# A change to a kernel

A Trainium2 kernel in raw Bass. Each change is traced through the code before it is run; then its result is given, and at the end why.

## The inputs

From the reference program:

~~~python
D_MODEL = 1024
BATCH = 1
SEQ = 256
DEPTH = 2
N_MIXERS = 4
ALPHA = (2 * DEPTH) ** 0.25
BETA = (8 * DEPTH) ** -0.25
LN_EPS = 1e-5
ML_HEADS = 4
ML_DV = D_MODEL // ML_HEADS
ML_DK = ML_DV // 2
ML_CHUNK = 64
ML_IN = 2 * ML_HEADS * ML_DK + 2 * D_MODEL + 4 * ML_HEADS
GLA_HEADS = 4
GLA_DK = D_MODEL // 2 // GLA_HEADS
GLA_DV = D_MODEL // GLA_HEADS
GLA_RANK = 16
GLA_TAU = 16.0
GLA_CHUNK = 32
GLA_IN = 2 * GLA_HEADS * GLA_DK + 2 * D_MODEL + 2 * GLA_RANK
LRU_WIDTH = D_MODEL
LRU_BLOCKS = 4
LRU_BW = LRU_WIDTH // LRU_BLOCKS
CONV_WIDTH = 4
LRU_C = 8.0
LRU_IN = 2 * LRU_WIDTH
MLA_HEADS = 8
MLA_NOPE = 128
MLA_ROPE = 64
MLA_DV = 128
MLA_Q_RANK = 384
MLA_KV_RANK = 256
MLA_IN = MLA_Q_RANK + MLA_KV_RANK + MLA_ROPE
ROPE_THETA = 10000.0
Q_BLOCK = 128
N_EXPERTS = 16
EXPERT_FF = 1024
CAPACITY_FACTOR = 2
N_MLSTM = (DEPTH - 0 + N_MIXERS - 1) // N_MIXERS
N_GLA = (DEPTH - 1 + N_MIXERS - 1) // N_MIXERS
N_LRU = (DEPTH - 2 + N_MIXERS - 1) // N_MIXERS
DEPTH_2 = 1
def setup_inputs(seed=0):
    out = dict(first_inputs(seed))
    for name, value in second_inputs(seed + 1).items():
        if name != "x":
            out[name + "_2"] = value
    return out
def setup_inputs(seed=0):
    import zlib
    import numpy as np
    out = dict(_drawn_inputs(seed))
    spreads = {}
    factors = {'mlstm_norm_g': 8.0,
     'gla_gate_b': 5.401,
     'gla_norm_g': 8.0,
     'attn_norm_2': 7.44,
     'ffn_norm_2': 3.907,
     'conv_b_2': 3.917,
     'final_norm_2': 2.865}
    for name, (base, spread) in spreads.items():
        noise = np.random.default_rng([zlib.crc32(name.encode()), seed]).standard_normal(out[name].shape)
        drawn = base * np.exp(spread * noise) if base else spread * noise
        out[name] = __import__('jax').numpy.asarray(drawn.astype(out[name].dtype))
    for name, factor in factors.items():
        out[name] = (out[name] * factor).astype(out[name].dtype)
    return out
~~~

## The kernel

This version passes the check below. Parts that the changes do not touch are left out, as marked.

~~~python
import math
from contextlib import ExitStack
import numpy as np
import concourse.bass as bass
from concourse import mybir
ALU = mybir.AluOpType
ACT = mybir.ActivationFunctionType
AX = mybir.AxisListType
F32 = mybir.dt.float32
U8 = mybir.dt.uint8
P = 128
S = 256
TT = S // P
D = 1024
KC = D // P
# ... lines 16 to 20 left out
H = 4
DK = 128
DV = 256
VW = DV + 1
GLA_TAU = 16.0
RANK = 16
E = 16
# ... lines 28 to 30 left out
AH = 16
# ... lines 32 to 34 left out
FF = 2816
FB = FF // P
UPT = FF // S
# ... lines 38 to 40 left out
T_MLSTM = 0
T_MOE = [8, 112]
T_GLA = 104
T_QKV = 208
T_WO = 214
# ... lines 46 to 49 left out
WROW = 3 * P
# ... lines 51 to 58 left out
    slots, before, held = [], [], []
    last = {s: None for s in range(SLOTS)}
    for n in range(T_DOWN + N_DOWN):
        layer = next((i for i, base in enumerate(T_MOE) if base <= n < base + E * TPE), None)
# ... lines 63 to 80 left out
        last[key] = n
    return slots, before, held
SLOT_OF, TILE_BEFORE, HELD_SLOTS = ring_plan()
def constants():
    i = np.arange(P)
    ident = np.eye(P, dtype=np.float32)
    flip = ident[::-1].copy()
    after = np.where(i[:, None] > i[None, :], BIG, 0).astype(np.float32)
    before = np.where(i[:, None] < i[None, :], BIG, 0).astype(np.float32)
# ... lines 90 to 107 left out
def build_in(nc, t, out, ctx):
    def sem(name):
        return ctx.enter_context(nc.semaphore(name))
    def sbuf(name, cols, dt=F32):
        return ctx.enter_context(nc.sbuf_tensor(name, [P, cols], dt))
    ring = sbuf("weight_ring", SLOTS * TILE)
    consts = sbuf("consts", 4 * P + CAP + DEPTH * E)
    ident = consts[:, 0:P]
# ... lines 116 to 128 left out
    ng_t = sbuf("head_gain", D)
    small = sbuf("small", 256)
    room = sbuf("phase_room", ROOM)
    x_tok = x_tok_t[:, :].rearrange("p (t d) -> p t d", t=TT)
    acc = acc_t[:, :].rearrange("p (t d) -> p t d", t=TT)
# ... lines 134 to 143 left out
    stats = small[:, 0:48].rearrange("p (n s) -> p n s", s=6)
# ... lines 145 to 148 left out
    qT = qkT_t[:, 0:H * S]
    kT = qkT_t[:, H * S:2 * H * S]
    v_aug = v_t.rearrange("p (t h w) -> p t h w", t=TT, w=VW)
    gate = gate_t.rearrange("p (t d) -> p t d", t=TT)
    gates_all = gate_t[:, 0:S]
    row_soft = mix_t[0:H, 40:552]
    row_m = mix_t[0:H, 552:1064]
    row_b = mix_t[0:H, 1064:1576]
    row_a = gb_t[0:H, 0:512]
    row_max = gb_t[0:H, 512:1024]
    wgate_t = mix_t[:, 3240 - 144:3240]
    wgate = wgate_t[:, 0:128].rearrange("p (k n) -> p k n", k=KC)
    decay = mix_t[:, 1704:1704 + 2 * 2 * 384].rearrange("p (b d n) -> p b d n", b=2, d=2)
# ... lines 162 to 167 stand in the diff
    b_cum = b_t.rearrange("p (n s) -> p n s", s=S)
    q_diff_t = mix_t[:, 2048:3072]
    wglr = b_t[:, 0:KC * 2 * RANK].rearrange("p (k n) -> p k n", k=KC)
# ... lines 171 to 182 left out
    ROUNDS, FIRST_ROUND = (4, 6), 8
# ... lines 184 to 209 left out
    bias_flip = acc_t[:, :].rearrange("p (b h n) -> p b h n", b=2, h=4)
# ... lines 211 to 235 left out
    def right_block(i, odd, half):
        rows = min(4, FB - 4 * i)
# ... lines 238 to 253 stand in the diff
    def tokens_sum(u, x):
        if SUMS_OF[u] == 4:
# ... lines 256 to 262 left out
    def product_done(eng, u, x, k=HALF - 1):
        if x == 4 or (x == 5 and u in OUTPUTS):
            eng.wait_ge(tile_used, T_BLOCK[u] + (1 if x == 5 else 2))
# ... lines 266 to 268 left out
    PS = [ctx.enter_context(nc.psum_tensor(f"bank{i}", [P, 512], F32)) for i in range(8)]
    bias_dram = nc.dram_tensor("bias_rows_dram", (AH, WROW), F32, kind="Internal")
# ... lines 271 to 281 left out
    gain_landed = sem("gain_landed")
    router_landed = sem("router_landed")
    ones_ready = sem("ones_ready")
    masks_ready = sem("masks_ready")
    tokens_ready = sem("tokens_ready")
    tr_done = sem("tr_done")
    tr_act, tr_dve = sem("tr_act"), sem("tr_dve")
# ... lines 289 to 295 stand in the diff
    dve_seq, act_seq = sem("dve_seq"), sem("act_seq")
# ... lines 297 to 304 left out
    gate_scalars = sem("gate_scalars")
    mb_done, scores_done = sem("mb_done"), sem("scores_done")
    spread_done = sem("spread_done")
# ... lines 308 to 314 stand in the diff
    z_done, z_ready, z_soft = sem("z_done"), sem("z_ready"), sem("z_soft")
# ... lines 316 to 341 left out
    relb_done, relb_copied, relb_stored = sem("relb_done"), sem("relb_copied"), sem("relb_stored")
    bias_landed = [sem("bias_landed0"), sem("bias_landed1")]
    s_done, max_done, probs_exp = sem("s_done"), sem("max_done"), sem("probs_exp")
# ... lines 345 to 351 left out
    blocks_summed, out_done, out_taken = sem("blocks_summed"), sem("out_done"), sem("out_taken")
# ... lines 353 to 367 left out
    def landings(n):
        twice = range(T_UP, T_DOWN)
# ... lines 370 to 375 stand in the diff
        def link(self, ins):
# ... lines 377 to 384 left out
    U_X0, U_Y0, U_M0, U_X1, U_Y1, U_M1, U_ATT, U_FFN, U_OUT = range(9)
    def tokens_count(use, tt):
# ... lines 387 to 394 stand in the diff
            return TT * LAYER_NORMS[3] + 2 * tt + (1 if n == LAYER_NORMS[3] else 2)
# ... lines 396 to 398 left out
    block = ctx.enter_context(nc.Block())
    @block.sync
    def _(sp):
        def free(n):
            if TILE_BEFORE[n] == HELD:
                sp.wait_ge(o_copied, AH // 2)
            elif TILE_BEFORE[n] is not None:
                sp.wait_ge(tile_used, TILE_BEFORE[n] + 1)
                if TILE_BEFORE[n] in [T_BLOCK[u] for u in OUTPUTS]:
                    sp.wait_ge(weights_summed[4], HALF * (T_BLOCK.index(TILE_BEFORE[n]) + 1))
            elif SLOT_OF[n] >= SLOTS:
                sp.wait_ge(tokens_ready, tokens_count(U_Y0 if n < T_GLA else U_Y1, TT - 1))
        def load(n, src, dst=None):
            free(n)
            sp.dma_start(slot(n) if dst is None else dst, src).then_inc(landed[SLOT_OF[n]], 16)
# ... lines 414 to 422 left out
        def experts(layer):
            ws = [t[w][layer].rearrange("e (p r k) n -> e r p (k n)", p=P, k=4)
                  for w in ("moe_w_gate", "moe_w_up", "moe_w_down")]
            for i in range(E * TPE):
                e, c = divmod(i, TPE)
                n, src = T_MOE[layer] + i, ws[c // 2][e, c % 2]
# ... lines 429 to 435 left out
                else:
                    dst, src = (x.rearrange("p (k n) -> p k n", k=4) for x in (slot(n), src))
# ... lines 438 to 440 left out
        for tt in range(TT):
# ... lines 442 to 460 left out
        for layer in range(DEPTH):
# ... lines 462 to 487 left out
        for i in range(2 * TT):
            tt, c = i // 2, slice(512 * (i % 2), 512 * (i % 2 + 1))
            sp.wait_ge(final_rows, i + 1)
            sp.dma_start(out[0, tt * P:(tt + 1) * P, c], acc[:, tt, c]).then_inc(out_landed, 16)
        sp.wait_ge(out_landed, 16 * 2 * TT)
    @block.gpsimd
    def _(pool):
        def row(dst, src, s):
            pool.dma_start(dst, src.partition_broadcast(P)).then_inc(s, 16)
# ... lines 497 to 503 left out
        nc.gpsimd.memset(rms_eps, RMS_EPS).then_inc(ones_ready, 1)
        nc.gpsimd.memset(v_aug[:, :, :, DV:VW], 1.0).then_inc(ones_ready, 1)
        nc.gpsimd.memset(bias_rows[:, S:WROW], BIG).then_inc(ones_ready, 1)
# ... lines 507 to 509 left out
        row(ng_t[:, :], t["mlstm_norm_g"][0], gain_landed)
        pool.wait_ge(small_landed[2], 16)
        nc.gpsimd.tensor_copy(level_masks[:, :], masks_f32).then_inc(masks_ready, 1)
# ... lines 513 to 520 stand in the diff
                last = nc.gpsimd.tensor_tensor(gate[:, i, c], gate[:, i, c], ng_t[:, c], ALU.mult)
            last.then_inc(gate_ready, 1)
        def first_weight_sums(u):
            for j in range(2):
                arrived(pool, T_BLOCK[u] + j)
            for k in range(HALF):
                a, b = weight_block(u, 0, 1)[:, k], weight_block(u, 0, 0)[:, k]
                nc.gpsimd.tensor_tensor(a, a, b, ALU.subtract).then_inc(weights_summed[1], 1)
        def last_weight_sums(u):
            for x, second in ((3, 0), (4, 1)):
                for k in range(HALF):
                    product_done(pool, u, x - 2)
                    pool.wait_ge(weights_summed[2], HALF * u + k + 1)
                    a, b = weight_block(u, 1, 1)[:, k], weight_block(u, second, 0)[:, k]
                    nc.gpsimd.tensor_tensor(b, a, b, ALU.subtract).then_inc(weights_summed[x], 1)
        def moe_small(layer, u_moe):
# ... lines 537 to 540 left out
            rows = [t["ln_g"][layer, 1], t["ln_b"][layer, 1], t["attn_norm_2"][0]]
            for i in range(ROUNDS[layer] // 2):
                pool.dma_start(norm_blocks[8 * i:8 * i + 8], rows[i].rearrange("(n p) -> n p", p=P)
# ... lines 544 to 552 stand in the diff
        moe_small(0, U_M0)
        pool.wait_ge(tile_used, T_GLA)
# ... lines 555 to 571 left out
        for i in range(4 * N_LEVELS):
# ... lines 573 to 575 left out
            to = diffs[key][x]
# ... lines 577 to 587 left out
        for part in (1, 2):
            output_gate(1, part)
        first_weight_sums(O_GLA)
        pool.wait_ge(gla_out, 2 * TT)
        norm_rows(t["ln_g"][1, 0], t["ln_b"][1, 0])
# ... lines 593 to 607 stand in the diff
        for j in range(3):
            pool.dma_start(conv_rows[:, j], t["conv_w_2"][0, j].rearrange("(n p) -> n p", p=P)
                           ).then_inc(small_landed[4], 16)
        pool.dma_start(conv_rows[:, 3], t["conv_b_2"][0].rearrange("(n p) -> n p", p=P)
# ... lines 612 to 617 stand in the diff
        bias_of(3)
        last_weight_sums(V_ATT)
        for u in (O_ATT, *UPS):
            first_weight_sums(u)
            last_weight_sums(u)
    @block.tensor
    def _(pe):
        mm = nc.tensor.matmul
        turn = nc.tensor.transpose
        def keep_busy(n, bank, left=consts[:, 0:P], right=consts[:, 0:S]):
            for _ in range(n):
                mm(bank[:, 0:right.shape[-1]], left, right, start=True, stop=True, skip_group_check=True)
        def turn_only(src, use, i):
# ... lines 631 to 635 left out
            for k in range(KC):
# ... lines 637 to 639 left out
                if k % 4 == 3:
                    last.then_inc(tr_done, 1)
# ... lines 642 to 650 left out
        def transposes(src, use, between=0):
            for i in range(TT):
                turn_only(src, use, i)
                if i == 0:
                    keep_busy(between, PS[3])
# ... lines 656 to 662 stand in the diff
            tt = p % 2
            for k in chunks:
                last = mm(bank[:, :], xT[:, k, tt * P:(tt + 1) * P], w[:, k, :],
                          start=(k == 0), stop=(k == KC - 1), skip_group_check=True)
            if chunks[-1] < KC - 1:
# ... lines 668 to 676 stand in the diff
                4: (tokens_block(1, 1), 1, 0)}[x]
            made = {4: 4, 5: 1, 6: 2, 7: 3}
# ... lines 679 to 692 stand in the diff
                if u in TURNED:
                    for c in range(4):
                        last = mm(bank[:, c * P:(c + 1) * P], w[:, k, c * P:(c + 1) * P], left[:, k],
                                  start=(first and c == 0), stop=(k == HALF - 1), skip_group_check=True)
                else:
                    last = mm(bank[:, :], left[:, k], w[:, k], start=first, stop=(k == HALF - 1),
                              skip_group_check=True)
                if x == 3 or k == HALF - 1:
                    if x == 4:
                        last.then_inc(tile_used, 1 if u in OUTPUTS else 2)
                    else:
                        last.then_inc(tile_used if x == 5 and u in OUTPUTS else out_done, 1)
        def block_project(u, use=None, src=acc):
# ... lines 706 to 718 left out
        def mlstm():
# ... lines 720 to 734 left out
            mm(PS[7][0:AH, 0:S], rel_T, dist_hot, start=True, stop=True).then_inc(relb_done, 1)
# ... lines 736 to 753 left out
            for c in range(4):
                for k in range(KC):
                    last = mm(PS[2 + c // 2][:, (c % 2) * S:(c % 2 + 1) * S], w[:, k, c * P:(c + 1) * P], xT[:, k, :],
                              start=(k == 0), stop=(k == KC - 1))
# ... lines 758 to 783 stand in the diff
                for s in range(TT):
# ... lines 785 to 796 stand in the diff
                        srcs = range(tt + 1) if d == 0 else range(tt, TT)
                        for s in srcs:
                            c = ((0, 2)[s] + tt - s if d == 0 else (0, 1)[s] + tt) * P
# ... lines 800 to 823 stand in the diff
            turn_only(x_tok, U_X1, 0)
            turned_bank(U_X1, 0)
            block_product(V_GLA, 1)
# ... lines 827 to 839 left out
            turn(PS[5][:, 0:8], gate_b_rows, ident[0:8, 0:8]).then_inc(glr_done, 1)
# ... lines 841 to 847 left out
            pe.wait_ge(out_taken, 9 * V_GLA + 6)
            for x in (1, 2):
                block_product(QK_GLA, x)
            pe.wait_ge(out_taken, 9 * V_GLA + 9)
            for x in (3, 6, 5, 7, 4):
                block_product(QK_GLA, x)
            def fill(first, last):
                while first < last:
# ... lines 856 to 863 stand in the diff
            pe.wait_ge(out_taken, 9 * QK_GLA + 9)
# ... lines 865 to 897 left out
        def moe(layer, use):
# ... lines 899 to 935 left out
            for e in range(E):
# ... lines 937 to 980 left out
                if 0 <= e - FIRST_ROUND < ROUNDS[layer]:
                    blocks = 4 * ROUNDS[layer]
                    pe.wait_ge(blocks_landed, 8 * sum(ROUNDS[:layer + 1]))
                    for i in range(4):
                        pick = 4 * (e - FIRST_ROUND) + i
# ... lines 986 to 1090 left out
        def ffn():
# ... lines 1092 to 1134 left out
            pe.wait_ge(out_taken, 9 * UPS[-1] + 6)
# ... lines 1136 to 1138 left out
            pe.wait_ge(out_taken, 9 * (UPS[-1] + 1))
# ... lines 1140 to 1156 left out
    def _(act):
# ... lines 1158 to 1160 left out
        def copy_turned(use, tt):
            for b in ((0, 1), (2,))[tt]:
                act.wait_ge(tr_done, 4 * use + b + 1)
                half = 4 * (b % 2)
                f(xT[:, half:half + 4, tt * P:(tt + 1) * P], PS[b][:, :].rearrange("p (k n) -> p k n", k=4), ACT.Copy
                  ).then_inc(tr_act, 1)
# ... lines 1167 to 1181 stand in the diff
            c = slice(tt * heads, (tt + 1) * heads)
            act.wait_ge(var_ready, var_count(norm, tt))
            f(deviation[:, c], meanvar[:, c, 1], ACT.Sqrt, bias=ln_eps).then_inc(root_done, 1)
        def scale_heads(layer, tt):
            m = TT * layer + tt
# ... lines 1187 to 1193 stand in the diff
            f(small[:, 250:251], ones[:, 0:1], ACT.Exp)
# ... lines 1195 to 1197 left out
        def mlstm():
            copy_transposes(U_X0)
            act.wait_ge(tile_used, T_MLSTM + 1)
# ... lines 1201 to 1204 left out
            f(bias_rows[:, 0:S], PS[7][0:AH, 0:S], ACT.Copy, scale=-1.0).then_inc(relb_copied, 1)
            act.wait_ge(gates_done, 1)
            f(gates_all, PS[4][:, 0:S], ACT.Identity, bias=gate_bias).then_inc(gates_biased, 1)
            act.wait_ge(gates_split, 1)
            link(f(row_soft, PS[6][0:H, :], ACT.Abs))
            link(f(row_soft, row_soft, ACT.Exp, scale=-1.0))
            f(row_soft, row_soft, ACT.Ln, bias=1.0).then_inc(gate_soft, 1)
            act.wait_ge(tile_used, T_MLSTM + 2)
# ... lines 1213 to 1218 stand in the diff
            for h in range(H):
# ... lines 1220 to 1224 left out
                own = w.rearrange("p d (c n) -> p d c n", c=3)[:, :, 0:3:2, :]
# ... lines 1226 to 1241 stand in the diff
            copy_turned(U_M0, 0)
            root(LAYER_NORMS[0], 1)
            exp_ahead()
        def gla():
            copy_turned(U_X1, 1)
            act.wait_ge(glr_done, 1)
            f(glrT, PS[4][:, 0:S], ACT.Copy).then_inc(glr_copied, 1)
            act.wait_ge(glr_done, 2)
            f(gate_b_cols, PS[5][:, 0:8], ACT.Copy).then_inc(glr_copied, 1)
# ... lines 1251 to 1254 left out
            for i in range(4 * N_LEVELS):
# ... lines 1256 to 1258 left out
                    act.wait_ge(scaled_done, i - 3)
# ... lines 1260 to 1269 stand in the diff
                copy_turned(U_Y1, tt)
# ... lines 1271 to 1274 left out
        def moe(layer, use):
            copy_turned(use, 1)
            act.wait_ge(logits_part, layer + 1)
            f(part_t, PS[0][:, 0:S], ACT.Copy).then_inc(logits_copied, 1)
# ... lines 1279 to 1289 left out
            for e in range(E):
# ... lines 1291 to 1299 left out
                f(silu_g, PS[2][:, 0:S], ACT.Silu).then_inc(silu_done, 1)
                act.wait_ge(turned, n + 2)
                act.wait_ge(comb_done, 2 * n + 1)
                f(selT, PS[2][:, S:2 * S], ACT.Copy).then_inc(turned_copied, 1)
# ... lines 1304 to 1321 left out
        def attention():
# ... lines 1323 to 1331 left out
            def weigh(pair):
                for h in (2 * pair, 2 * pair + 1):
                    exps(h)
# ... lines 1335 to 1363 left out
        def ffn():
# ... lines 1365 to 1370 left out
            for s, i in enumerate(CONV_ORDER):
# ... lines 1372 to 1377 left out
                for c in range(4):
                    n = 2 * i + c % 2 + FB * (c // 2)
                    src = PS[c // 2][:, (c % 2) * S:(c % 2 + 1) * S] if s == 0 else pre[s % 2][:, c]
                    f(conv[:, s % 2, c], src, ACT.Identity, scale=conv_cols[:, 2, n:n + 1],
                      bias=conv_cols[:, 3, n:n + 1]).then_inc(taps_done, 1)
                if s % 2 == 0:
                    for done in range(max(s - 1, 0), s + 1):
                        act.wait_ge(conv_done, done + 1)
                        f(conv[:, done % 2, 0:2], conv[:, done % 2, 0:2], ACT.Silu).then_inc(ff_silu, 1)
# ... lines 1387 to 1407 left out
    def _(dve):
# ... lines 1409 to 1411 left out
        def copy_transposes(use):
            dve.wait_ge(tr_done, 4 * use + 4)
# ... lines 1414 to 1422 stand in the diff
            dve.wait_ge(root_done, root_count(HEAD_NORMS[layer], tt))
            v.reciprocal(inv_spread[:, n0:n0 + H], deviation[:, n0:n0 + H]).then_inc(heads_inv, 1)
# ... lines 1425 to 1431 stand in the diff
            for j in rest:
                last = v.bn_stats(stats[:, 2 * tt + j], halves[j])
# ... lines 1434 to 1456 left out
        def left_and_right_sums(u):
            v.tensor_tensor(tokens_sum(u, 1), tokens_block(1, 0), tokens_block(1, 1), ALU.add).then_inc(blocks_summed, 1)
            dve.wait_ge(blocks_summed, 4 * SUMS_OF[u] + 1)
            v.tensor_tensor(tokens_sum(u, 2), tokens_sum(u, 1), tokens_block(0, 0), ALU.subtract).then_inc(blocks_summed, 1)
            dve.wait_ge(blocks_summed, 4 * SUMS_OF[u] + 2)
# ... lines 1462 to 1464 left out
        def second_weight_sums(u):
            for k in range(HALF):
                dve.wait_ge(weights_summed[1], HALF * u + k + 1)
                product_done(dve, u, 3, k)
                a, b = weight_block(u, 1, 1)[:, k], weight_block(u, 0, 1)[:, k]
                v.tensor_tensor(a, a, b, ALU.subtract).then_inc(weights_summed[2], 1)
        def stream(tt, j):
            return x_tok[:, tt, j * 512:(j + 1) * 512]
        def add_product(u, number, x, tt, j, scale=None, op=ALU.add):
            product_done(dve, u, x)
            if number > 1:
                dve.wait_ge(out_taken, 9 * u + number - 1)
            bank = PS[BLOCK_BANKS[u][x]]
# ... lines 1478 to 1481 left out
            last.then_inc(out_taken, 1)
        def take_value(u, number, x, tt, j, op=ALU.add):
            product_done(dve, u, x)
            if number > 1:
                dve.wait_ge(out_taken, 9 * u + number - 1)
            bank, tokens, scale = PS[BLOCK_BANKS[u][x]][:, :], slice(tt * P, (tt + 1) * P), None
            if u == V_ATT:
                to = av[:, tt, 512 * j:512 * (j + 1)]
            elif u in TURNED:
                bank = bank.rearrange("p (c n) -> p c n", n=P)
                if u == QK_GLA:
                    to = (kT if j else qT).rearrange("p (c n) -> p c n", n=S)[:, :, tokens]
                    scale = None if j else DK ** -0.5
                elif u in (QK_LOW, QK_HIGH):
                    at = 8 * j + 4 * (u - QK_LOW)
                    to = aqk[:, at:at + 4, tokens]
                    if j == 0:
# ... lines 1499 to 1504 stand in the diff
                last = v.tensor_copy(to, bank) if scale is None else v.tensor_scalar(to, bank, scale, None, ALU.mult)
            elif scale is None:
                last = v.tensor_tensor(to, to, bank, op)
            else:
                last = v.scalar_tensor_tensor(to, bank, scale if op == ALU.add else -scale, to, ALU.mult, ALU.add)
            last.then_inc(out_taken, 1)
# ... lines 1511 to 1515 left out
        def middle_values(u):
            take_value(u, 4, 6, 0, 1)
            take_value(u, 5, 5, 0, 1)
            take_value(u, 6, 5, 1, 1, None)
            take_value(u, 7, 7, 1, 1)
            take_value(u, 8, 7, 1, 0, None)
        def last_values(u):
            take_value(u, 9, 4, 1, 0, ALU.subtract)
        def residual_norm(use, u):
# ... lines 1525 to 1530 left out
            dve.wait_ge(out_taken, 9 * u + 2)
# ... lines 1532 to 1542 left out
            dve.wait_ge(out_taken, 9 * u + 9)
            layer_norm(use, 1, [stream(1, 0), stream(1, 1)], (0,))
        def mlstm():
            v.memset(xT_t[:, 0:S], 0.0).then_inc(zeros_ready, 1)
            copy_transposes(U_X0)
            dve.wait_ge(tile_used, T_MLSTM + 1)
# ... lines 1549 to 1555 left out
            dve.wait_ge(ones_ready, 1)
# ... lines 1557 to 1567 left out
            v.tensor_tensor(row_m, row_b, row_max, ALU.add).then_inc(gate_rows, 1)
# ... lines 1569 to 1571 left out
            left_and_right_sums(V_MLSTM)
# ... lines 1573 to 1580 stand in the diff
                    dve.wait_ge(num_done, h - 1)
                w = decay[:, h % 2]
                for d in range(2):
# ... lines 1584 to 1590 stand in the diff
            def weigh(h):
                dve.wait_ge(decay_done, h + 1)
                dve.wait_ge(scores_done, h + 1)
                w, sc = decay[:, h % 2], PS[6]
                for d, c, n, q in ((0, 0, 256, 0), (0, 256, 128, 384), (1, 0, 128, 0), (1, 128, 256, 256)):
                    last = v.tensor_tensor(w[:, d, c:c + n], w[:, d, c:c + n], sc[:, q:q + n], ALU.mult)
                last.then_inc(weights_done, 1)
            def take_head(h):
                dve.wait_ge(num_done, h + 1)
                for o in range(4):
                    last = v.tensor_reduce(den[:, o:o + 1], PS[o][:, DV:VW], AX.X, ALU.max,
                                           apply_absolute_value=True)
                link(last)
                floor = floor_cols.rearrange("p (d t h) -> p t d h", d=2, t=TT)[:, :, :, h]
                dens = den.rearrange("p (t d) -> p t d", t=TT)
# ... lines 1606 to 1640 stand in the diff
            copy_transposes(U_X1)
# ... lines 1642 to 1665 left out
            dve.wait_ge(out_taken, 9 * (QK_GLA + 1))
            def scale(m):
# ... lines 1668 to 1670 left out
                for w in range(2):
                    dve.wait_ge(decays_exp, 2 * m + w + 1)
                    c = w * H * S + 512 * x
                    v.tensor_tensor(qk_dec[:, w, 512 * x:512 * (x + 1)], qkT_t[:, c:c + 512],
                                    PS[4 + 2 * x + w][:, :], ALU.mult).then_inc(scaled_done, 1)
            def place(m):
# ... lines 1677 to 1680 left out
                src = PS[2 + x][:, :].rearrange("p (c h n) -> p c h n", c=TT, h=2)
# ... lines 1682 to 1724 left out
        def moe(layer, use):
# ... lines 1726 to 1735 left out
            work, pick, count = affT_t[0:E, :], picked_t[0:E, :], work_t[0:E, :]
# ... lines 1737 to 1930 left out
        def final_norm():
# ... lines 1932 to 1934 left out
            def add(tt, j, bank, op=ALU.add):
# ... lines 1936 to 2019 left out
~~~

## The check

Each version is built for the chip and then run in the instruction-level simulator with its race detector on. The run must end, and the outputs must be finite and agree with the reference within bounds. A version can fail by a data race, a semaphore race, a deadlock, NaN or inf, wrong values, a read of memory that it has not written, or a refusal by the build. The simulator fills memory that was never written with NaN and refuses most reads of bytes that still belong to an earlier tile. The race detector takes semaphore waits and drains, with what follows from them, as order. Queue order serves between TensorE's matmuls and transposes, except in the row-tile case below; on another engine it does not order a compute instruction's write after an earlier compute instruction's read, whatever the distance. It also counts as data races, when nothing orders them, two engines on one PSUM bank and 32-partition quadrant, reads included; two matmuls from different row tiles of one tiling mode into one bank and quadrant; and two Pool instructions in which different Q7 cores both read or both write the same 16 partitions, the cores being counted from each operand's start partition. A wait on an engine's compute instruction covers its earlier compute instructions. Most reads of SBUF or PSUM bytes last written under another tensor's name are refused, padding included.

## Change 1, to the kernel above

~~~diff
--- before.py
+++ after.py
@@ -162,6 +162,7 @@
     gate_bias = small[:, 80:81]
     a_cols = small[:, 96:112]
     floor_cols = small[:, 112:128]
+    max_cols = small[:, 160:176]
     den = small[:, 128:132]
     inv_den = small[:, 132:136]
     b_t = mix_t[:, 0:2 * H * S]
@@ -238,16 +239,17 @@
         w = ring[:, SLOT_OF[T_DOWN + i] * TILE:SLOT_OF[T_DOWN + i] * TILE + rows * D]
         return w.rearrange("p (k n) -> p k n", k=rows)[:, odd::2, 512 * half:512 * (half + 1)]
     STEPS = (1, 2, 3, 6, 5, 7, 4)
-    V_MLSTM, O_MLSTM, V_GLA, QK_GLA, O_GLA, QK_LOW, QK_HIGH, V_ATT, O_ATT = range(9)
-    UPS = range(9, 9 + UPT // 2)
-    T_BLOCK = (T_MLSTM + 2, T_MLSTM + 6, T_GLA, T_GLA + 2, T_GLA + 6, T_QKV, T_QKV + 2, T_QKV + 4, T_WO,
+    V_MLSTM, G_MLSTM, O_MLSTM, V_GLA, QK_GLA, O_GLA, QK_LOW, QK_HIGH, V_ATT, O_ATT = range(10)
+    UPS = range(10, 10 + UPT // 2)
+    T_BLOCK = (T_MLSTM + 2, T_MLSTM + 4, T_MLSTM + 6, T_GLA, T_GLA + 2, T_GLA + 6, T_QKV, T_QKV + 2, T_QKV + 4, T_WO,
                *range(T_UP + 1, T_DOWN, 2))
     OUTPUTS, TURNED = (O_MLSTM, O_GLA, O_ATT), (QK_GLA, QK_LOW, QK_HIGH, *UPS)
     HALF = KC // 2
     BLOCK_BANKS = [{1: a, 2: b, 3: c, 6: a, 5: d, 7: a, 4: b} for a, b, c, d in (
         (0, 1, 2, 3), (4, 5, 6, 7), (0, 1, 2, 3), (2, 3, 0, 1), (4, 5, 6, 7), (4, 5, 6, 7), (0, 1, 2, 3), (0, 1, 2, 3),
         (4, 5, 6, 7), *(((0, 1, 2, 3) if u % 2 == 0 else (4, 5, 6, 7)) for u in UPS))]
-    SUMS_OF = (0, 1, 2, 2, 3, 4, 4, 4, 5, *(6 for _ in UPS))
+    BLOCK_BANKS.insert(G_MLSTM, {1: 5, 2: 7, 3: 4, 6: 5, 5: 7, 7: 5, 4: 6})
+    SUMS_OF = (0, 0, 1, 2, 2, 3, 4, 4, 4, 5, *(6 for _ in UPS))
     sums_room = {2: gb_t[:, :]}
     def tokens_block(tt, second):
         return xT[:, HALF * second:HALF * (second + 1), tt * P:(tt + 1) * P]
@@ -289,7 +291,7 @@
     proj_act, proj_dve = sem("proj_act"), sem("proj_dve")
     piece_done = sem("piece_done")
     piece_out = sem("piece_out")
-    gate_ready = sem("gate_ready")
+    gate_act, gate_ready = sem("gate_act"), sem("gate_ready")
     var_ready = sem("var_ready")
     root_done = sem("root_done")
     x_sum = sem("x_sum")
@@ -308,7 +310,7 @@
     decay_done = sem("decay_done")
     weights_done = sem("weights_done")
     num_done = sem("num_done")
-    head_out = sem("head_out")
+    head_read = sem("head_read")
     heads_gated, heads_inv, heads_act = sem("heads_gated"), sem("heads_inv"), sem("heads_act")
     glr_done, glr_copied = sem("glr_done"), sem("glr_copied")
     glr_zero = sem("glr_zero")
@@ -370,6 +372,10 @@
         return 16 * sum(2 if m in twice else 1 for m in range(n + 1) if SLOT_OF[m] == SLOT_OF[n])
     def arrived(pe, n):
         pe.wait_ge(landed[SLOT_OF[n]], landings(n))
+    def spread_max(h, block):
+        return PS[block][:, VW:VW + P] if h else PS[4][:, block * P:(block + 1) * P]
+    def gated_head(layer, tt, h):
+        return PS[4 * layer + 2 * tt + h // 2][:, (h % 2) * DV:(h % 2 + 1) * DV]
     class Chain:
         def __init__(self, eng, s):
             self.eng, self.s, self.n = eng, s, 0
@@ -387,8 +393,6 @@
         if use == U_ATT:
             return TT * (use - 1) + 2 * (tt + 1)
         return TT * (use - 1 + (use >= U_ATT)) + tt + 1
-    def pieces_before(layer):
-        return 4 * layer
     HEAD_NORMS, LAYER_NORMS, RMS_NORMS = (0, 3), (1, 2, 4, 5), (6, 7, 8)
     def root_count(n, tt):
         if n in (LAYER_NORMS[3], RMS_NORMS[0]):
@@ -513,8 +517,14 @@
         pool.wait_ge(relb_copied, 1)
         pool.wait_ge(ones_ready, 3)
         pool.dma_start(bias_dram.ap(), bias_rows).then_inc(relb_stored, 16)
+        def first_output_gate(part):
+            pool.wait_ge(gain_landed, 16)
+            for n, (tt, j) in (((0, (0, 0)),), ((1, (0, 1)),), ((2, (1, 1)), (3, (1, 0))))[part]:
+                pool.wait_ge(gate_act, n + 1)
+                c = slice(512 * j, 512 * (j + 1))
+                nc.gpsimd.tensor_tensor(gate[:, tt, c], gate[:, tt, c], ng_t[:, c], ALU.mult).then_inc(gate_ready, 1)
         def output_gate(layer, part):
-            pool.wait_ge(piece_out, pieces_before(layer) + 2 + part)
+            pool.wait_ge(piece_out, 2 + part)
             pool.wait_ge(gain_landed, 16 * (layer + 1))
             c = slice(512 * min(part, 1), 512 * min(part, 1) + 512)
             for i in (range(TT) if part == 0 else (part - 1,)):
@@ -544,9 +554,11 @@
                                ).then_inc(blocks_landed, 16)
         first_weight_sums(V_MLSTM)
         last_weight_sums(V_MLSTM)
+        first_weight_sums(G_MLSTM)
+        last_weight_sums(G_MLSTM)
+        for part in range(3):
+            first_output_gate(part)
         first_weight_sums(O_MLSTM)
-        for part in range(3):
-            output_gate(0, part)
         pool.wait_ge(weights_done, H)
         norm_rows(t["ln_g"][0, 0], t["ln_b"][0, 0])
         last_weight_sums(O_MLSTM)
@@ -593,15 +605,6 @@
         last_weight_sums(O_GLA)
         moe_small(1, U_M1)
         first_weight_sums(QK_LOW)
-        def bias_of(g):
-            if g >= 2:
-                pool.wait_ge(max_done, 4 * (g - 1))
-            src = bass.AP(bias_dram, 4 * g * WROW, [[1, P], [WROW, 4], [1, S]])
-            pool.dma_start(bias_flip[:, g % 2], src).then_inc(bias_landed[g % 2], 16)
-        pool.wait_ge(relb_stored, 16)
-        pool.wait_ge(tr_done, 4 * (U_ATT + 1))
-        for g in range(2):
-            bias_of(g)
         last_weight_sums(QK_LOW)
         first_weight_sums(QK_HIGH)
         pool.wait_ge(tokens_ready, tokens_count(U_ATT, TT - 1))
@@ -612,6 +615,15 @@
                        ).then_inc(small_landed[4], 16)
         row(ng_t[:, :], t["final_norm_2"], gain_landed)
         row(bias_row, t["ffn_norm_2"][0], rows_landed)
+        pool.wait_ge(relb_stored, 16)
+        pool.wait_ge(tr_done, 4 * (U_ATT + 1))
+        def bias_of(g):
+            if g >= 2:
+                pool.wait_ge(max_done, 4 * (g - 1))
+            src = bass.AP(bias_dram, 4 * g * WROW, [[1, P], [WROW, 4], [1, S]])
+            pool.dma_start(bias_flip[:, g % 2], src).then_inc(bias_landed[g % 2], 16)
+        for g in range(2):
+            bias_of(g)
         last_weight_sums(QK_HIGH)
         bias_of(2)
         first_weight_sums(V_ATT)
@@ -656,7 +668,7 @@
         def projected(i):
             pe.wait_ge(proj_act, i + 1)
             pe.wait_ge(proj_dve, i + 1)
-        def piece(layer, n, p, bank, chunks=range(KC)):
+        def piece(n, p, bank, chunks=range(KC)):
             if p % 2 == 0 and chunks[0] == 0:
                 arrived(pe, n)
             w = slot(n).rearrange("p (k n) -> p k n", k=KC)
@@ -668,9 +680,9 @@
                 return
             last.then_inc(piece_done, 1)
             if p % 2 == 1:
-                pe.wait_ge(piece_done, pieces_before(layer) + p + 1)
+                pe.wait_ge(piece_done, p + 1)
                 pe.sem_inc(tile_used, 1)
-        def block_product(u, x):
+        def block_product(u, x, chunks=range(HALF)):
             left, second, columns = {
                 1: (tokens_block(0, 0), 0, 0), 2: (tokens_block(0, 1), 1, 0), 3: (tokens_sum(u, 4), 1, 1),
                 6: (tokens_sum(u, 2), 1, 1), 5: (tokens_sum(u, 1), 0, 1), 7: (tokens_sum(u, 3), 0, 0),
@@ -679,14 +691,18 @@
             w = weight_block(u, second, columns)
             if x in (1, 2, 3):
                 arrived(pe, T_BLOCK[u] + (1 - columns if u in OUTPUTS else columns))
+            if u == O_MLSTM and x in (2, 3):
+                pe.wait_ge(out_taken, 9 * G_MLSTM + (8 if x == 2 else 9))
             if x == 3:
                 pe.wait_ge(blocks_summed, 4 * SUMS_OF[u] + 3)
             elif x == 6:
                 pe.wait_ge(out_taken, 9 * u + 1)
+            elif x == 5 and u == G_MLSTM:
+                pe.wait_ge(out_taken, 9 * u + 2)
             elif x == 7:
                 pe.wait_ge(blocks_summed, 4 * SUMS_OF[u] + 4)
                 pe.wait_ge(out_taken, 9 * u + 4)
-            for k in range(HALF):
+            for k in chunks:
                 if x in made:
                     pe.wait_ge(weights_summed[made[x]], HALF * u + k + 1)
                 bank, first = PS[BLOCK_BANKS[u][x]], x not in (6, 7) and k == 0
@@ -758,26 +774,20 @@
             last.then_inc(tile_used, 1)
             pe.wait_ge(gate_rows, 1)
             pe.wait_ge(relb_copied, 1)
-            for q, rows in enumerate((row_a, row_m)):
+            for q, rows in enumerate((row_a, row_m, row_max)):
                 for d in range(2):
                     for tt in range(TT):
                         c = ((q * 2 + d) * 2 + tt) * H
                         last = turn(PS[7][:, c:c + H], rows[:, d * S + tt * P:d * S + (tt + 1) * P],
                                     ident[0:H, 0:H])
             last.then_inc(gate_columns, 1)
-            block_product(V_MLSTM, 1)
-            block_product(V_MLSTM, 2)
-            projected(1)
-            for x in (3, 6, 5, 7, 4):
-                block_product(V_MLSTM, x)
-            pe.wait_ge(gate_scalars, 1)
-            pe.wait_ge(ones_ready, 3)
             def head_scores(h):
                 if h >= 1:
                     pe.wait_ge(decay_done, h)
-                pick = ident[0:H, h:h + 1].to_broadcast([H, P])
                 for d in range(2):
-                    last = mm(PS[4][:, d * S:(d + 1) * S], pick, row_max[:, d * S:(d + 1) * S], start=True, stop=True)
+                    for tt in range(TT):
+                        c = (2 * d + tt) * H + h
+                        last = turn(spread_max(h, 2 * d + tt), max_cols[:, c:c + 1].to_broadcast([P, P]), ident)
                 last.then_inc(mb_done, 1)
                 if h >= 1:
                     pe.wait_ge(weights_done, h)
@@ -785,12 +795,22 @@
                     last = mm(PS[6][:, s * S:(s + 1) * S], kT[:, h * S + s * P:h * S + (s + 1) * P],
                               qT[:, h * S:(h + 1) * S], start=True, stop=True)
                 last.then_inc(scores_done, 1)
+            block_product(V_MLSTM, 1)
+            block_product(V_MLSTM, 2)
+            projected(1)
+            for x in (3, 6, 5):
+                block_product(V_MLSTM, x)
+            pe.wait_ge(gate_scalars, 1)
+            head_scores(0)
+            for x in (7, 4):
+                block_product(V_MLSTM, x)
+            pe.wait_ge(ones_ready, 3)
             def head_sums(h):
                 pe.wait_ge(weights_done, h + 1)
                 if h == 0:
                     pe.wait_ge(out_taken, 9 * (V_MLSTM + 1))
                 if h >= 1:
-                    pe.wait_ge(head_out, h)
+                    pe.wait_ge(head_read, h)
                 w = decay[:, h % 2]
                 for tt in range(TT):
                     for d in range(2):
@@ -800,24 +820,23 @@
                             last = mm(PS[2 * tt + d][:, 0:VW], w[:, d, c:c + P], v_aug[:, s, h, :],
                                       start=(s == srcs[0]), stop=(s == srcs[-1]))
                 last.then_inc(num_done, 1)
-            def gate_piece(p, first, last):
-                if p >= 2 and first == 0:
-                    pe.wait_ge(piece_out, p - 1)
-                piece(0, T_MLSTM + 4 + p // 2, p, PS[5 + 2 * (p % 2)], range(first, last))
-            for h in range(H):
-                head_scores(h)
-                if h == 0:
-                    gate_piece(0, 0, 6)
-                elif h == 1:
-                    gate_piece(0, 6, KC)
-                    gate_piece(1, 0, 5)
-                elif h == 2:
-                    gate_piece(1, 5, KC)
-                    gate_piece(2, 0, 3)
-                else:
-                    gate_piece(2, 3, KC)
-                head_sums(h)
-            gate_piece(3, 0, KC)
+            head_sums(0)
+            head_scores(1)
+            block_product(G_MLSTM, 1)
+            block_product(G_MLSTM, 2, range(2))
+            head_sums(1)
+            head_scores(2)
+            block_product(G_MLSTM, 2, range(2, HALF))
+            block_product(G_MLSTM, 3)
+            head_sums(2)
+            head_scores(3)
+            block_product(G_MLSTM, 6)
+            block_product(G_MLSTM, 5, range(2))
+            head_sums(3)
+            block_product(G_MLSTM, 5, range(2, HALF))
+            block_product(G_MLSTM, 7)
+            block_product(G_MLSTM, 4)
+            pe.wait_ge(out_taken, 9 * G_MLSTM + 3)
             block_project(O_MLSTM, U_Y0)
         def gla():
             keep_busy(4, PS[0])
@@ -856,8 +875,8 @@
                     n, k = first // KC, first % KC
                     stop = min(KC, k + last - first)
                     if k == 0 and n >= 2:
-                        pe.wait_ge(piece_out, pieces_before(1) + n - 1)
-                    piece(1, T_GLA + 4 + n // 2, n, PS[n % 2], range(k, stop))
+                        pe.wait_ge(piece_out, n - 1)
+                    piece(T_GLA + 4 + n // 2, n, PS[n % 2], range(k, stop))
                     first += stop - k
             pe.wait_ge(out_taken, 9 * QK_GLA + 6)
             fill(0, 3)
@@ -1167,15 +1186,15 @@
         def copy_transposes(use):
             for tt in range(TT):
                 copy_turned(use, tt)
-        def take_gate(first, n, bank, fn):
-            act.wait_ge(piece_done, first + n + 1)
+        def take_gate(n, bank, fn):
+            act.wait_ge(piece_done, n + 1)
             c = slice((n // 2) * 512, (n // 2 + 1) * 512)
             if n == 0:
                 f(gate[:, 0, c], bank[:, :], ACT.Copy).then_inc(piece_out, 1)
             elif n >= 2:
                 f(gate[:, n % 2, c], bank[:, :], fn).then_inc(piece_out, 1)
             else:
-                act.wait_ge(piece_out, first + n)
+                act.wait_ge(piece_out, n)
                 f(gate[:, 0, c], gate[:, 0, c], fn)
                 f(gate[:, 1, c], bank[:, :], fn).then_inc(piece_out, 1)
         def root(norm, tt, heads=1):
@@ -1187,7 +1206,7 @@
             act.wait_ge(heads_gated, m + 1)
             act.wait_ge(heads_inv, m + 1)
             for h in range(H // 2, H):
-                last = f(acc[:, tt, h * DV:(h + 1) * DV], PS[5 + 2 * tt][:, (h % 2) * DV:(h % 2 + 1) * DV], ACT.Identity,
+                last = f(acc[:, tt, h * DV:(h + 1) * DV], gated_head(layer, tt, h), ACT.Identity,
                          scale=inv_spread[:, tt * H + h:tt * H + h + 1])
             last.then_inc(heads_act, 1)
         def exp_ahead():
@@ -1213,6 +1232,7 @@
             f(kT[:, 0:512], PS[2][:, :], ACT.Copy).then_inc(proj_act, 1)
             act.wait_ge(gate_columns, 1)
             f(a_cols, PS[7][:, 0:16], ACT.Copy)
+            f(max_cols, PS[7][:, 32:48], ACT.Copy)
             link(f(floor_cols, PS[7][:, 16:32], ACT.Exp, scale=-1.0))
             act.sem_inc(gate_scalars, 1)
             act.wait_ge(relb_stored, 16)
@@ -1226,16 +1246,20 @@
                 f(own, own, ACT.Exp, scale=-1.0)
                 for d in range(2):
                     col = (3 * d) * H + h
-                    last = f(w[:, d, P:2 * P], PS[4][:, (1 + d) * P:(2 + d) * P], ACT.Exp,
+                    last = f(w[:, d, P:2 * P], spread_max(h, 1 + d), ACT.Exp,
                              bias=a_cols[:, col:col + 1], scale=-1.0)
                 last.then_inc(decay_done, 1)
-                if h >= 1:
-                    n = h - 1
-                    take_gate(pieces_before(0), n, PS[5 + 2 * (n % 2)], ACT.Sigmoid)
+            def squash(n, tt, j):
+                act.wait_ge(out_taken, 9 * G_MLSTM + n)
+                g = gate[:, tt, 512 * j:512 * (j + 1)]
+                f(g, g, ACT.Sigmoid).then_inc(gate_act, 1)
+            squash(2, 0, 0)
+            squash(5, 0, 1)
             roots(HEAD_NORMS[0], H)
             scale_heads(0, 0)
-            take_gate(pieces_before(0), 3, PS[7], ACT.Sigmoid)
+            squash(7, 1, 1)
             copy_turned(U_Y0, 0)
+            squash(9, 1, 0)
             scale_heads(0, 1)
             copy_turned(U_Y0, 1)
             root(LAYER_NORMS[0], 0)
@@ -1260,10 +1284,10 @@
                 f(PS[4 + 2 * x + key][:, :], diffs[key][x], ACT.Exp, scale=1.0 / GLA_TAU).then_inc(decays_exp, 1)
                 if i in (4 * 2 + 3, 4 * 4 + 3):
                     n = i // 8 - 1
-                    take_gate(pieces_before(1), n, PS[n], ACT.Silu)
+                    take_gate(n, PS[n], ACT.Silu)
             act.wait_ge(decays_exp, 4 * N_LEVELS)
             for n in (2, 3):
-                take_gate(pieces_before(1), n, PS[n % 2], ACT.Silu)
+                take_gate(n, PS[n % 2], ACT.Silu)
             for tt in range(TT):
                 root(HEAD_NORMS[1], tt, H)
                 scale_heads(1, tt)
@@ -1414,9 +1438,10 @@
             v.tensor_copy(xT[:, 4:8, P:S], PS[3][:, :].rearrange("p (k n) -> p k n", k=4)).then_inc(tr_dve, 1)
         def head_norm(layer, tt, src):
             n0, m = tt * H, TT * layer + tt
-            dve.wait_ge(gate_ready, 3 * layer + 2 + tt)
-            for h in range(H):
-                last = v.scalar_tensor_tensor(PS[4 + 2 * tt + h // 2][:, (h % 2) * DV:(h % 2 + 1) * DV], src(h),
+            for h in (2, 3, 0, 1) if tt else range(H):
+                if h % 2 == 0:
+                    dve.wait_ge(gate_ready, (4 - h // 2 if tt else 1 + h // 2) if layer == 0 else 4 + 2 + tt)
+                last = v.scalar_tensor_tensor(gated_head(layer, tt, h), src(h),
                                               meanvar[:, n0 + h, 0:1], gate[:, tt, h * DV:(h + 1) * DV],
                                               ALU.subtract, ALU.mult)
             last.then_inc(heads_gated, 1)
@@ -1425,7 +1450,7 @@
             dve.wait_ge(heads_gated, m + 1)
             dve.wait_ge(heads_inv, m + 1)
             for h in range(H // 2):
-                last = v.tensor_scalar(acc[:, tt, h * DV:(h + 1) * DV], PS[4 + 2 * tt][:, h * DV:(h + 1) * DV],
+                last = v.tensor_scalar(acc[:, tt, h * DV:(h + 1) * DV], gated_head(layer, tt, h),
                                        inv_spread[:, n0 + h:n0 + h + 1], None, ALU.mult)
             last.then_inc(tokens_ready, 1)
         def layer_moments(tt, halves, rest):
@@ -1499,6 +1524,8 @@
                         to, scale = to[:, :, ::-1], -AD ** -0.5
                 else:
                     to = pre[j][:, :, tokens]
+            elif u == G_MLSTM:
+                to = gate[:, tt, 512 * j:512 * (j + 1)]
             else:
                 to, bank = v_aug[:, tt, 2 * j:2 * (j + 1), 0:DV], bank.rearrange("p (h w) -> p h w", w=DV)
             if op is None:
@@ -1573,8 +1600,8 @@
             dve.wait_ge(tile_used, T_MLSTM + 2)
             v.tensor_copy(kT[:, 512:1024], PS[3][:, :]).then_inc(proj_dve, 1)
             first_values(V_MLSTM)
-            middle_values(V_MLSTM)
-            last_values(V_MLSTM)
+            for n, x, tt, j, op in ((4, 6, 0, 1, ALU.add), (5, 5, 0, 1, ALU.add), (6, 5, 1, 1, None)):
+                take_value(V_MLSTM, n, x, tt, j, op)
             def spread(h):
                 dve.wait_ge(mb_done, h + 1)
                 if h >= 2:
@@ -1584,7 +1611,7 @@
                     for s in range(TT):
                         col = (d * 2 + s) * H + h
                         last = v.scalar_tensor_tensor(w[:, d, 2 * s * P:(2 * s + 1) * P],
-                                                      PS[4][:, (2 * d + s) * P:(2 * d + s + 1) * P],
+                                                      spread_max(h, 2 * d + s),
                                                       a_cols[:, col:col + 1], mask_before if d else mask_after,
                                                       ALU.subtract, ALU.max)
                 last.then_inc(spread_done, 1)
@@ -1606,35 +1633,55 @@
                 link(v.tensor_tensor(dens, dens, floor, ALU.max))
                 link(v.reciprocal(inv_den, den))
                 for tt in range(TT):
-                    last = v.tensor_scalar(acc[:, tt, h * DV:(h + 1) * DV], PS[2 * tt][:, 0:DV],
+                    last = v.tensor_scalar(head(tt, h), PS[2 * tt][:, 0:DV],
                                            inv_den[:, 2 * tt:2 * tt + 1], None, ALU.mult)
                 link(last)
                 for tt in range(TT):
-                    last = v.scalar_tensor_tensor(acc[:, tt, h * DV:(h + 1) * DV], PS[2 * tt + 1][:, 0:DV],
-                                                  inv_den[:, 2 * tt + 1:2 * tt + 2], acc[:, tt, h * DV:(h + 1) * DV],
+                    last = v.scalar_tensor_tensor(head(tt, h), PS[2 * tt + 1][:, 0:DV],
+                                                  inv_den[:, 2 * tt + 1:2 * tt + 2], head(tt, h),
                                                   ALU.mult, ALU.add)
-                last.then_inc(head_out, 1)
-                dve.wait_ge(head_out, h + 1)
+                last.then_inc(head_read, 1)
+            def head_moments(h):
+                dve.wait_ge(head_read, h + 1)
                 for tt in range(TT):
-                    last = v.bn_stats(stats[:, tt * H + h], acc[:, tt, h * DV:(h + 1) * DV])
+                    last = v.bn_stats(stats[:, tt * H + h], head(tt, h))
                 link(last)
                 for tt in range(TT):
                     last = v.bn_aggr(meanvar[:, tt * H + h], stats[:, tt * H + h])
                 if h == H - 1:
                     last.then_inc(var_ready, 2)
+            def head(tt, h):
+                return (kT if tt else qT)[:, h * S:(h + 1) * S]
             dve.wait_ge(gate_scalars, 1)
             dve.wait_ge(const_landed, 16)
             spread(0)
-            for h in range(H):
-                weigh(h)
-                if h + 1 < H:
-                    spread(h + 1)
+            take_value(V_MLSTM, 7, 7, 1, 1)
+            take_value(V_MLSTM, 8, 7, 1, 0, None)
+            weigh(0)
+            last_values(V_MLSTM)
+            for h in range(H - 1):
+                spread(h + 1)
                 take_head(h)
+                weigh(h + 1)
+                head_moments(h)
+                if h == 0:
+                    take_value(G_MLSTM, 1, 1, 0, 0, None)
+                elif h == 1:
+                    take_value(G_MLSTM, 2, 2, 0, 0)
+                    second_weight_sums(G_MLSTM)
+                    take_value(G_MLSTM, 3, 3, 0, 1, None)
+                else:
+                    take_value(G_MLSTM, 4, 6, 0, 1)
+            take_head(H - 1)
+            take_value(G_MLSTM, 5, 5, 0, 1)
+            head_moments(H - 1)
+            take_value(G_MLSTM, 6, 5, 1, 1, None)
             dve.wait_ge(var_ready, 2)
-            for tt in range(TT):
-                if tt == 1:
-                    dve.wait_ge(piece_out, 4)
-                head_norm(0, tt, lambda h: acc[:, tt, h * DV:(h + 1) * DV])
+            head_norm(0, 0, lambda h: head(0, h))
+            take_value(G_MLSTM, 7, 7, 1, 1)
+            take_value(G_MLSTM, 8, 7, 1, 0, None)
+            last_values(G_MLSTM)
+            head_norm(0, 1, lambda h: head(1, h))
             copy_transposes(U_Y0)
             residual_norm(0, O_MLSTM)
         def gla():
~~~

### Trace

1. Hunks in order.
- `max_cols = small[:, 160:176]` is new.
- `G_MLSTM` becomes block product 1 over tiles T_MLSTM+4 and +5, on banks {1: 5, 2: 7, 3: 4, 6: 5, 5: 7, 7: 5, 4: 6}. `SUMS_OF` and `UPS` shift.
- `gate_act` is added and `head_out` becomes `head_read`.
- `spread_max` and `gated_head` choose banks; `pieces_before` goes.
- Pool: new `first_output_gate`, sums for G, `bias_of` moved later.
- PE: `row_max` is turned into PS[7] columns 32:48; the spread is done by transposes; product and head steps are interleaved.
- ACT: copies `max_cols`, reads `spread_max`, runs `squash`.
- DVE: `head_norm` order and banks, a G destination in `take_value`, heads kept in qT/kT, new loop order.

2. `max_cols`: for q = 2, c runs from ((4+0)*2+0)*4 = 32 to 47, so `PS[7][:, 32:48]` is written before `gate_columns`. ACT copies it, then links `floor_cols`, then does `act.sem_inc(gate_scalars, 1)`. PE does `pe.wait_ge(gate_scalars, 1)` before `head_scores(0)`. The column for (d, tt, h) is (2d+tt)*4+h on both sides. Whether columns 160:176 of `small` overlap another view lies in omitted lines.

3. The transpose: its input is a [P, P] broadcast of one column, so output row j holds max_cols[p] at column p, on every partition. That is the row spread the old pick matmul made. It is fp32 into fp32 PSUM. The width is right: 257+128 = 385 of 512.

4. Can `start` of a spread transpose damage sums in banks 0 to 3? `head_sums(0)` finishes its groups before `head_scores(1)` is issued, and clearing bits leaves data alone. Column 256 (the denominator) is outside 257:385. Later sums begin with `start=(s == srcs[0])`. No damage.

5. PE writes to banks 0..3 against DVE reads: `head_scores(1)` writes PS[0..3] after `num_done` reaches 1, while `take_head(0)` wants to read them. DVE runs `spread(1)` first, with `dve.wait_ge(mb_done, 2)`, so the transposes are complete before `take_head(0)`. `head_sums(1)` then waits `head_read` >= 1. These two engines are ordered.

6. The third engine on those banks is ACT. For h = 1 it reads `spread_max(h, 1 + d)`, which is PS[1][:, 257:385] and PS[2][:, 257:385]. Before that it executes `f(own, own, ACT.Exp, scale=-1.0)` on blocks that `spread(1)` wrote, so it comes after `spread_done` of that trip. Does DVE touch PS[1] or PS[2] in that interval? The new loop gives `spread(h + 1)`, `take_head(h)`, `weigh(h + 1)`. `take_head(0)` begins with `dve.wait_ge(num_done, h + 1)`, value 1, already met because PE issued `head_sums(0)` before the transposes behind `mb_done` 2. It then reads `PS[o][:, DV:VW]` for o = 0..3, then PS[0] and PS[2] columns 0:256, then PS[1] and PS[3].

7. What might order that ACT read and these DVE reads? DVE's wait on ACT's finish is `dve.wait_ge(decay_done, h + 1)` inside `weigh`; for head 1 it stands after `take_head(0)`. `num_done` 1 depends on `weights_done` 1 and hence `decay_done` 1, the previous trip only. In the other direction, ACT would have to wait for something after `take_head(0)`: `head_read` is a new name, so no unchanged line can wait on it, and `weights_done` 2 itself needs `decay_done` 2. Five ACT lines at the loop head are left out. A wait there for `weights_done` 2 would be circular, and no printed line supplies the edge.

8. In the earlier version both engines read the spread from PS[4], and `take_head` used PS[0..3], so this pair did not exist. With `weigh(h); spread(h + 1); take_head(h)` nothing needed to order ACT against `take_head`. The new placement makes a bank conflict: same banks 1 and 2, all four quadrants, disjoint columns. The Trainium skill's page on PSUM states that ScalarE reading with VectorE reading on one bank and quadrant raises the collision even at disjoint columns, and the check counts reads.

9. Likelihood in time: after `spread_done` ACT spends an exponential over `own` before reading PS[1] and PS[2], while DVE goes through four one-column reductions, links and two 256-column products. Overlap is plausible, and an order-based detector does not need it. Trips h = 2 and h = 3 repeat the pair.

10. Deadlock? `second_weight_sums(G)` is run at h = 1 after `take_value(G, 2)`. PE issues product 2's rest and product 3 after `head_scores(2)`, whose needs (`decay_done` 2, `weights_done` 2) are met by then. Pool's last sums wait for product 1 and `weights_summed[2]`, then serve products 5, 6 and 4. Product 6 needs `out_taken` 10, product 5 needs 11, and product 7 needs 13, each provided by a DVE step that does not wait on the product itself. `squash(2)`, `(5)`, `(7)`, `(9)` wait for 11, 14, 16, 18; `gate_ready` 2 needs only the first two, so `head_norm(0, 0)` proceeds. No cycle appears.

11. G's banks: PS[4] is taken by product 3 after `head_scores(2)`, which followed `decay_done` 1, so head 0's spread is read. PS[6] is used by product 4 only after `head_sums(3)`, hence `weights_done` 4. PS[5] is overwritten by product 6 after `out_taken` 10, and PS[7] by product 5 after 11. `block_project(O_MLSTM)` follows `out_taken` 12, while its products 2 and 3 wait for 17 and 18. These hold.

12. Heads kept in qT/kT: `head(tt, h)` overwrites slice h after `num_done` h+1, and PE read that slice for the scores earlier in its own program. The two-step `link` orders write and reread. `gated_head(0, ...)` writes banks 0..3 after DVE's own wait for the last `head_read`, in `head_moments`. Bias loads merely move later with their waits.

13. Weighing: the circuits of semaphores close and the arithmetic of the spread agrees. The one open pair is ACT's `spread_max(1, 1)` and `(1, 2)` reads against DVE's `take_head(0)` on banks 1 and 2, unordered on every schedule by the printed lines. The forecast is a data race by PSUM bank conflict, first met at head 1.

Verdict before the run: it fails with a data race (chance of passing: 8 in 100).

### Result

The version failed with a data race.

~~~text
PsumBankConflict: PSUM bank conflict (core 0): Activation READ(bank1) and the earlier DVE READ(bank1) both use PSUM bank 1, partitions 0-31, and nothing orders them: the earlier instruction is DVE instruction #43 and engine Activation is only synchronized with DVE instructions through #41.
Prior Instruction I-7995 : DVE TensorReduce out=[dt.float32@small_set+129:[[256, 128], [1, 1]]] in=[dt.float32@bank1_set+256:[[512, 128], [1, 1]]] op=AluOpType.max axis=AxisListType.X apply_absolute_value=True 
Current Instruction I-7118 : ACT Activation out=[dt.float32@phase_room_set+8752:[[9392, 128], [1, 128]]] in=[dt.float32@bank1_set+257:[[512, 128], [1, 128]], dt.float32@small_set+97:[[256, 128], [1, 1]], -1, 0] func=ActivationFunctionType.Exp 
~~~

## Trying a fix

Step 7 found it. The `bank1_set+257` activation is ACT's `spread_max(h, 1)` read. The `bank1_set+256` reduction is DVE instruction #43 in `take_head`, while ACT is synchronized only through #41. The moved `take_head(h)` needs `decay_done` at `h + 2` first, which covers banks 1 and 2.

~~~diff
--- before.py
+++ after.py
@@ -1662,4 +1662,5 @@
             for h in range(H - 1):
                 spread(h + 1)
+                dve.wait_ge(decay_done, h + 2)
                 take_head(h)
                 weigh(h + 1)
~~~

Each trip now puts ACT's reads of banks 1 and 2 before `take_head(h)`, for `h` 0 to 2. The last `take_head` already follows `decay_done` 4. `spread(h + 1)` precedes the wait and no printed ACT wait ahead of that `decay_done` needs the held head, so a cycle is unlikely. A hidden second fault remains possible where banks 0 to 3 pass from `head_norm` to the transposes of `O_MLSTM`, whose lines are partly left out. Chance of passing: 83 in 100.

The patched version failed with a data race.

~~~text
PsumBankConflict: PSUM bank conflict (core 0): Activation READ(bank0) and the earlier PE WRITE(bank0) both use PSUM bank 0, partitions 0-31, and nothing orders them: the earlier instruction is PE instruction #4173 and engine Activation is only synchronized with PE instructions through #4162. Two engines may not access one 2048-byte PSUM bank within the same 32-partition quadrant at the same time, reads included and whether or not their bytes overlap (here partitions 0-127 on PE and 0-127 on Activation): the bank is one single-ported RAM per partition and the hardware does not arbitrate. On trn2 the NEFF runs to completion and NRT reports TRAINIUM_NC_ERROR_TYPE_PSUM_COLLISION (NRT_EXEC_COMPLETED_WITH_ERR, code 1004), a colliding read can return corrupted data and a colliding Activation or DVE write is mostly dropped; measured for every pairing of a PE write, an Activation read or write and a DVE read or write in one block, clean across quadrants and across banks. Order the two with a semaphore wait, or put them on different banks. (neuron-cc's scheduler fences such pairs, in a pass co
~~~

### A second try, on top of the first

The first try cleared the fault at banks 1 and 2; another one that it hid now shows. The message is cut before its instruction lines, so the place is likely rather than certain: ACT reads bank 0, PE #4173 writes it, and ACT is synchronized only through #4162. Inserting `G_MLSTM` moved `UPS` from `range(9, ...)` to `range(10, ...)`, but `BLOCK_BANKS` still chooses by `u % 2 == 0`. The first up product thus fell from banks 4 to 7 onto 0 to 3, while `ffn` at `s == 0` reads `PS[c // 2]`, banks 0 and 1. Its product 1 has 16 matmuls into bank 0, which suits the distance of 11. The repair restores the alternation from `UPS[0]`, as every fixed bank in `ffn` was laid out for it.

~~~diff
--- before.py
+++ after.py
@@ -248,5 +248,5 @@
     BLOCK_BANKS = [{1: a, 2: b, 3: c, 6: a, 5: d, 7: a, 4: b} for a, b, c, d in (
         (0, 1, 2, 3), (4, 5, 6, 7), (0, 1, 2, 3), (2, 3, 0, 1), (4, 5, 6, 7), (4, 5, 6, 7), (0, 1, 2, 3), (0, 1, 2, 3),
-        (4, 5, 6, 7), *(((0, 1, 2, 3) if u % 2 == 0 else (4, 5, 6, 7)) for u in UPS))]
+        (4, 5, 6, 7), *(((0, 1, 2, 3) if (u - UPS[0]) % 2 else (4, 5, 6, 7)) for u in UPS))]
     BLOCK_BANKS.insert(G_MLSTM, {1: 5, 2: 7, 3: 4, 6: 5, 5: 7, 7: 5, 4: 6})
     SUMS_OF = (0, 0, 1, 2, 2, 3, 4, 4, 4, 5, *(6 for _ in UPS))
~~~

The five up products again take banks 4 to 7, 0 to 3, and so on, ending on 4 to 7, exactly as in the passing kernel. Product 1 of `UPS[0]` then leaves the banks that the first convolution reads, and no count changes. `O_ATT` used banks 4 to 7 before it there too. The remaining risk is that the cut message names another place, or that a left-out line tests a product number's parity. Chance of passing: 88 in 100.

The patched version passed the check.

The first patch cures the named pair; it also holds `take_head`'s reads of banks 0 and 3, giving up that overlap. The second run's fault lies elsewhere. The pass, with no chip run, bears out the bank patch, but product 1 of `UPS[0]` as the colliding writer was a guess at left-out `ffn` lines, and so is "every fixed bank". The five up products keep the passing kernel's banks. The first patch was run alone; the second was not run without it.

## Why change 1 failed

The rule that decides the first fault is the check's: two engines on one PSUM bank and quadrant need an order, reads included. Before the change, ACT read the spread from `PS[4]` while `take_head` read PS[0] to PS[3], so the banks were disjoint.

The second rule is the same one, reached through numbering: a bank chosen by the parity of a product's number moves when a product is inserted before it. `UPS` began at an odd number and so on banks 4 to 7. That kept the first up product off the fixed `PS[c // 2]` of `ffn`, which the first run never reached.

The hazard is real on the chip: the Trainium skill's PSUM page reports that overlapping ScalarE and VectorE reads, disjoint columns included, raise `PSUM_COLLISION`, mostly with wrong data. It reports the same error for a TensorE write against a ScalarE read. Whether they overlap in this kernel was not run.

The trace in hindsight. The verdict was right, and steps 6 and 7 decided it. The first message settles the doubt over the left-out ACT lines. Step 13 is false where it calls this "The one open pair": a second one, at bank 0, showed once the first was closed. Step 1 notes that `UPS` shifts but does not follow that into `u % 2 == 0`.

Step 10 is incomplete where it says Pool's last sums "wait for product 1" and false where it says they "then serve products 5, 6 and 4". Its `product_done(pool, u, x - 2)` waits for product 1 and then product 2, and `made = {4: 4, 5: 1, 6: 2, 7: 3}` makes those sums serve products 7 and 4; product 5 uses Pool's first sums and product 6 DVE's. Step 11 is false where it says PS[5] "is overwritten by product 6": `first` is false for products 6 and 7, so they add onto that bank; the wait for `out_taken` 10 that it names stands.

Step 9's timing is a guess. The patched version ran to its end, and the patches take away no wait, so step 10's finding of no cycle holds.

To carry over. When a change moves scratch into spare columns of PSUM banks that another engine reads, list the readers and writers of each bank and find an order, from a wait, a drain or what follows from them, between every two on different engines that share a 32-partition quadrant, reads included; disjoint columns give no safety. When it inserts an entry into a numbered list, recheck every choice computed from that number, such as one by its parity.
